# A change to a kernel

A Trainium2 kernel in raw Bass. Each change is traced through the code before it is run; then its result is given, and at the end why.

## The inputs

From the reference program:

~~~python
D_MODEL = 1024
BATCH = 1
SEQ = 256
DEPTH = 2
GRID_W = 64
CTX_LEN = 256
N_MIXERS = 2
EPS = 1e-6
N_MOD = 6
M_HEADS = 8
M_DK = 64
M_DV = 128
M_CHUNK = 64
M_CONV = 3
M_F_BIAS = 3.5
H_HEADS = 8
H_DK = 128
H_DV = 128
H_CHUNK = 32
FFN_HIDDEN = 2816
N_EXPERTS = 8
TOP_K = 2
EXPERT_HIDDEN = 2816
F32 = jnp.float32
kernel_name = 'hybrid_mlstm_hgrn2_moe_dit'
_drawn_inputs = setup_inputs
def setup_inputs(seed: int = 0) -> dict:
    key = jax.random.key(seed)
    keys = jax.random.split(key, 24)
    D = D_MODEL
    n_even = (DEPTH + 1) // 2
    n_odd = DEPTH // 2
    m_in = 2 * M_HEADS * M_DK + 2 * M_HEADS * M_DV + 4 * M_HEADS
    h_in = 3 * H_HEADS * H_DK + 2 * H_HEADS * H_DV
    def nrm(k, shape, scale):
        return jax.random.normal(k, shape, jnp.float32) * scale
    gate_offset = jnp.tile(jnp.array([0.0, M_F_BIAS, 0.0, M_F_BIAS], jnp.float32)[:, None], (1, M_HEADS))
    return {
        'x': nrm(keys[0], (BATCH, SEQ, D), 1.0),
        'c': nrm(keys[1], (BATCH, D), 1.0),
        'ctx': nrm(keys[2], (BATCH, CTX_LEN, D), 1.0),
        'c_ctx': nrm(keys[3], (D,), 1.0),
        'mod_w': nrm(keys[4], (DEPTH, D, N_MOD * D), 0.5 * D ** -0.5),
        'mod_b': nrm(keys[5], (DEPTH, N_MOD * D), 0.02),
        'norm_g': 1.0 + nrm(keys[6], (DEPTH, 4, D), 0.1),
        'm_w_in': nrm(keys[7], (n_even, D, m_in), D ** -0.5),
        'm_b_gate': gate_offset + nrm(keys[8], (n_even, 4, M_HEADS), 0.5),
        'm_w_conv': nrm(keys[9], (n_even, M_CONV, 2 * M_HEADS * M_DK), M_CONV ** -0.5),
        'm_g_head': 1.0 + nrm(keys[10], (n_even, M_HEADS * M_DV), 0.1),
        'm_w_out': nrm(keys[11], (n_even, M_HEADS * M_DV, D), (M_HEADS * M_DV) ** -0.5),
        'h_w_in': nrm(keys[12], (n_odd, D, h_in), D ** -0.5),
        'h_b_f': nrm(keys[13], (n_odd, 2, H_HEADS * H_DK), 0.1),
        'h_lb_raw': nrm(keys[14], (n_odd, 2, H_HEADS * H_DK), 1.0),
        'h_g_head': 1.0 + nrm(keys[15], (n_odd, H_HEADS * H_DV), 0.1),
        'h_w_out': nrm(keys[16], (n_odd, H_HEADS * H_DV, D), (H_HEADS * H_DV) ** -0.5),
        'f_w_gu': nrm(keys[17], (n_even, D, 2 * FFN_HIDDEN), D ** -0.5),
        'f_w_down': nrm(keys[18], (n_even, FFN_HIDDEN, D), FFN_HIDDEN ** -0.5),
        'e_w_router': nrm(keys[19], (n_odd, D, N_EXPERTS), D ** -0.5),
        'e_b_router': nrm(keys[20], (n_odd, N_EXPERTS), 0.01),
        'e_w_gu': nrm(keys[21], (n_odd, N_EXPERTS, D, 2 * EXPERT_HIDDEN), D ** -0.5),
        'e_w_down': nrm(keys[22], (n_odd, N_EXPERTS, EXPERT_HIDDEN, D), EXPERT_HIDDEN ** -0.5),
    }
def setup_inputs(seed=0):
    import zlib
    import numpy as np
    out = dict(_drawn_inputs(seed))
    spreads = {}
    factors = {'h_b_f': 2.876, 'e_b_router': 8.0}
    for name, (base, spread) in spreads.items():
        noise = np.random.default_rng([zlib.crc32(name.encode()), seed]).standard_normal(out[name].shape)
        drawn = base * np.exp(spread * noise) if base else spread * noise
        out[name] = jnp.asarray(drawn.astype(out[name].dtype))
    for name, factor in factors.items():
        out[name] = (out[name] * factor).astype(out[name].dtype)
    return out
~~~

## The kernel

This version passes the check below. Parts that the changes do not touch are left out, as marked.

~~~python
from contextlib import ExitStack
import concourse.bass as bass
from concourse import mybir
from concourse.alu_op_type import AluOpType as ALU
F32 = mybir.dt.float32
F32R = mybir.dt.float32r
I32 = mybir.dt.int32
U8 = mybir.dt.uint8
ACT = mybir.ActivationFunctionType
AX = mybir.AxisListType
P = 128
D = 1024
# ... lines 13 to 38 left out
E_N = 352
E_TILES = FFN // E_N
# ... lines 41 to 54 left out
class WeightStream:
    def __init__(self, ring, loaded):
        self.ring, self.loaded = ring, loaded
        self.parts, self.value, self.sent = [], [], 0
        self.count = [0] * RING
# ... lines 60 to 63 left out
    def add(self, *parts):
        n = len(self.parts)
        self.parts.append(parts)
        self.count[n % RING] += 16 * len(parts)
        self.value.append(self.count[n % RING])
# ... lines 69 to 119 left out
class Background:
# ... lines 121 to 157 left out
    def load_gain(self, sp, q):
        layer, m = self.MODS[q]
        gain = self.k.a["norm_g"][layer, 1 if m == 2 else 3:2 if m == 2 else 4, :].to_broadcast([P, D])
        for j in self.streams(q):
            sp.dma_start(self.k.gate[:, m // 3, j, :], gain).then_inc(self.gain_in, 16)
    def op(self, dve, i, n):
        q, c = i // KD, i % KD
        streams = self.streams(q)
        j = streams[n]
        if n == 0:
            dve.wait_ge(self.loaded[i % BG_RING], 16 * (i // BG_RING + 1))
        if c == 0:
            if n == 0:
                dve.wait_ge(self.bias_in, 16 * (q + 1))
                if q in self.ACC_BEFORE:
                    dve.wait_ge(self.summed, self.first_step[self.ACC_BEFORE[q] + 1])
        else:
            dve.wait_ge(self.used, self.ops_through(i - 1) - len(streams) + n + 1)
        self.nc.vector.scalar_tensor_tensor(out=self.acc[q][j], in0=self.slot(i), scalar=self.k.c_cols[:, c, j:j + 1],
                                            in1=self.bias_rows[q] if c == 0 else self.acc[q][j],
                                            op0=ALU.mult, op1=ALU.add).then_inc(self.used, 1)
    def item(self, dve, i):
        for n in range(len(self.streams(i // KD))):
            self.op(dve, i, n)
    def sum(self, pe, q, n, bank, taken):
        k, streams = self.k, self.streams(q)
        pe.wait_ge(self.used, self.first_op[q + 1])
        if taken:
            pe.wait_ge(self.taken, taken)
        if self.is_gate(q):
            j, half = streams[n // 2], n % 2
            last = self.nc.tensor.matmul(k.ps[:, bank, :], k.ones[:, :], self.acc[q][j][:, half * HALF:(half + 1) * HALF],
                                         start=True, stop=True)
        else:
            for j in streams:
                for c in range(KD):
                    last = self.nc.tensor.matmul(k.ps[:, bank, 2 * c + j:2 * c + j + 1], self.acc[q][j][:, c * P:(c + 1) * P],
                                                 k.ones[:, 0:1], start=True, stop=True)
        last.then_inc(self.summed, 1)
    def take(self, dve, q, n, bank):
        k, streams = self.k, self.streams(q)
        layer, m = self.MODS[q]
        dve.wait_ge(self.summed, self.first_step[q] + n + 1)
        if self.is_gate(q):
            dve.wait_ge(self.gain_in, 16 * self.gains_before[q + 1])
            j, half = streams[n // 2], n % 2
            gate = k.gate[:, m // 3, j, half * HALF:(half + 1) * HALF]
            self.nc.vector.tensor_tensor(gate, gate, k.ps[:, bank, :], ALU.mult).then_inc(self.taken, 1)
        else:
            j0, j1 = streams[0], streams[-1] + 1
            self.nc.vector.tensor_copy(k.mod_cols[:, m, :, j0:j1],
                                       k.ps[:, bank, 0:2 * KD].rearrange("p (c j) -> p c j", j=2)[:, :, j0:j1]).then_inc(self.taken, 1)
    def scale(self, dve, q):
# ... lines 211 to 216 stand in the diff
                                            in1=gain.unsqueeze(2).to_broadcast([P, KD, 2]), op0=ALU.add, op1=ALU.mult)
FIRST = 4
BANK_ORDER = (0, 1, 5, 6, 7, 2, 3, 4)
def opening(k):
    nc, a = k.nc, k.a
    c_in, rows_in, small_in = k.sem("c_in"), k.sem("rows_in"), k.sem("small_in")
    made, same_made, iota_made = k.sem("ones_made"), k.sem("same_made"), k.sem("iota_made")
    silu_done, lb_done, turned, c_turned = k.sem("silu_done"), k.sem("lb_done"), k.sem("rows_turned"), k.sem("c_turned")
    own, lb_ready, c_ready, cols_kept = k.sem("setup_chain"), k.sem("lb_ready"), k.sem("c_ready"), k.sem("cols_kept")
    first_in = [k.sem(f"first_in{n}") for n in range(FIRST)]
# ... lines 227 to 233 left out
    with nc.Block() as block:
# ... lines 235 to 251 left out
        def _(pool):
            pool.memset(k.ones[:, :], 1.0).then_inc(made, 1)
            pool.wait_ge(made, 1)
            pool.affine_select(out=k.ident[:, :], in_=k.ones[:, :], compare_op=ALU.is_equal, fill=0.0, base=0,
                               pattern=[[-1, P]], channel_multiplier=1).then_inc(made, 1)
            pool.affine_select(out=k.before[:, :], in_=k.ones[:, :], compare_op=ALU.is_gt, fill=0.0, base=0,
                               pattern=[[1, P]], channel_multiplier=-1).then_inc(made, 1)
            pool.affine_select(out=k.after[:, :], in_=k.ones[:, :], compare_op=ALU.is_gt, fill=0.0, base=0,
# ... lines 260 to 262 left out
            for i in range(8):
                size, n = 2 ** i, P // 2 ** i
                view = same[:, i, :].rearrange("p (b l) -> p b l", l=size)
                pool.affine_select(out=view, in_=k.ones[:, :].rearrange("p (b l) -> p b l", l=size),
# ... lines 267 to 273 left out
        def _(act):
# ... lines 275 to 302 left out
            nc.scalar.activation(k.rms[:, 0:NT], k.ssq[:, 0:NT], ACT.Sqrt, bias=k.eps[:, 0:1], scale=1.0 / D).then_inc(root, 1)
# ... lines 304 to 306 left out
            for n, c in enumerate(BANK_ORDER):
                if n % 2:
                    act.wait_ge(tok_turned, n + 1)
                    for j in range(2):
                        nc.scalar.activation(k.u_raw[:, c, j * 256:(j + 1) * 256], k.ps[:, c, j * 256:(j + 1) * 256], ACT.Identity,
                                             bias=k.mod_cols[:, 0, c, j:j + 1], scale=k.mod_scale[:, 0, c, j:j + 1])
        @block.tensor
        def _(pe):
            pe.wait_ge(made, 2)
            pe.wait_ge(silu_done, 1)
            nc.tensor.transpose(k.ps[:, 1, 0:16], k.crows[0:16, :], k.ident[0:16, 0:16]).then_inc(c_turned, 1)
            pe.wait_ge(rows_in, 112)
            nc.tensor.transpose(k.ps[:, 0, 0:120], k.vrows[0:120, :], k.ident[0:120, 0:120])
            nc.tensor.transpose(k.ps[:, 0, 128:144], k.brows[0:16, :], k.ident[0:16, 0:16])
            nc.tensor.transpose(k.ps[:, 0, 256:288], k.crows[0:32, :], k.ident[0:32, 0:32]).then_inc(turned, 1)
            def turn_row(n):
                pe.wait_ge(row_copied, n + 1)
                for c in range(4):
                    at = (4 * n + c) * 2
                    last = nc.tensor.matmul(k.ps[:, 4, at:at + 2], rows[0:2, n % 2, c * P:(c + 1) * P], k.ident[0:2, 0:2],
# ... lines 327 to 339 left out
            def turn_tokens(c):
                for i in range(NT):
                    last = nc.tensor.transpose(k.ps[:, c, i * P:(i + 1) * P], k.tok[:, i, c * P:(c + 1) * P], k.ident[:, :])
# ... lines 343 to 353 left out
        def _(dve):
# ... lines 355 to 367 left out
            for g, (src, dst) in enumerate(((0, 0), (16, 8), (8, 0), (24, 8))):
                nc.vector.tensor_copy(k.gate_sel[0:32, g, dst:dst + 8], k.ident[0:32, src:src + 8])
# ... lines 370 to 385 left out
            nc.vector.tensor_tensor(k.mod_cols[:, 0:2, :, :],
                                    k.ps[:, 4, 0:4 * KD].rearrange("p (m c j) -> p m c j", m=2, j=2),
                                    k.bias_col[:, 0:2 * KD].rearrange("p (m c) -> p m c", m=2).unsqueeze(3).to_broadcast([P, 2, KD, 2]),
# ... lines 389 to 398 left out
def norm_in(k, name, which, tiles, column_major=False, u_cols=None):
    u_cols = k.u_cols if u_cols is None else u_cols
# ... lines 401 to 403 left out
    t0, t1 = tiles[0], tiles[-1] + 1
    streams = [j for j in range(2) if 2 * j in tiles]
# ... lines 406 to 412 left out
    with nc.Block() as block:
        @block.scalar
        def _(act):
            for i in tiles:
                nc.scalar.activation(k.tok[:, i, :], k.resid[:, i, :], ACT.Square,
                                     accum_out=k.ssq[:, i:i + 1]).then_inc(squared, 1)
            act.wait_ge(squared, len(tiles))
            nc.scalar.activation(k.rms[:, t0:t1], k.ssq[:, t0:t1], ACT.Sqrt, bias=k.eps[:, 0:1],
                                 scale=1.0 / D).then_inc(root, 1)
            for c in range(1, KD, 2):
                act.wait_ge(turned, c + 1)
                for j in streams:
                    src, dst = views(c, j)
                    nc.scalar.activation(dst, src, ACT.Identity, bias=k.mod_cols[:, 3 * which, c, j:j + 1],
                                         scale=k.mod_scale[:, which, c, j:j + 1])
        @block.vector
        def _(dve):
            dve.wait_ge(root, 1)
            nc.vector.reciprocal(k.rstd[:, t0:t1], k.rms[:, t0:t1]).then_inc(recip, 1)
            dve.wait_ge(recip, 1)
            for i in tiles:
                nc.vector.tensor_scalar(k.tok[:, i, :], k.resid[:, i, :], k.rstd[:, i:i + 1], None,
                                        ALU.mult).then_inc(normed, 1)
            for c in range(0, KD, 2):
                dve.wait_ge(turned, c + 1)
                for j in streams:
                    src, dst = views(c, j)
                    nc.vector.tensor_scalar(dst, src, k.mod_scale[:, which, c, j:j + 1],
# ... lines 441 to 446 stand in the diff
                    last = nc.tensor.transpose(k.ps[:, c, i * P:(i + 1) * P], k.tok[:, i, c * P:(c + 1) * P], k.ident[:, :])
                    if i == tiles[-1]:
                        last.then_inc(turned, 1)
def residual_scalar(k, act, r, tiles, copies, summed=None):
    nc = k.nc
    if copies:
        for n, i in enumerate(tiles):
            act.wait_ge(r.ready, r.ready_value(i, 0))
            nc.scalar.activation(k.tok[:, i, 0:HALF], k.ps[:, r.bank(i, 0), :], ACT.Copy).then_inc(r.copied_a, 1)
    for n, i in enumerate(tiles):
        if copies:
            act.wait_ge(r.copied_a, n + 1)
# ... lines 459 to 463 left out
        nc.scalar.activation(k.rms[:, i:i + 1], k.ssq[:, i:i + 1], ACT.Sqrt, bias=k.eps[:, 0:1],
                             scale=1.0 / D).then_inc(r.root, 1)
def residual_vector(k, dve, r, tiles, which, copies):
    nc = k.nc
    if copies:
        for n, i in enumerate(tiles):
            dve.wait_ge(r.ready, r.ready_value(i, 1))
            nc.vector.tensor_copy(k.tok[:, i, HALF:D], k.ps[:, r.bank(i, 1), :]).then_inc(r.copied_b, 1)
    chain = Chain(dve, r.chain)
    for n, i in enumerate(tiles):
# ... lines 474 to 478 left out
def residual_sems(k, name, bank, ready_value):
    r = Names()
    r.bank, r.ready_value = bank, ready_value
    r.ready, r.copied_a, r.copied_b = k.sem(name + "_ready"), k.sem(name + "_copied_a"), k.sem(name + "_copied_b")
    r.squared, r.root, r.chain, r.added = (k.sem(f"{name}_{n}") for n in ("squared", "root", "chain", "added"))
    return r
class Pieces:
    def __init__(self, k, name, u0, kinds, jobs, ready, high, low):
# ... lines 487 to 491 left out
        self.count = 4 * len(kinds)
# ... lines 493 to 503 left out
    def done(self, p):
        if self.by_rows(p) and p % 4 < 3:
            return self.rows_used, sum(self.by_rows(i) and i % 4 < 3 for i in range(p + 1))
        return self.ready, (self.jobs[p // 4][-1] if self.by_rows(p) else self.jobs[p // 4][p % 4]) + 1
    def split_high(self, act, p):
        if p >= self.count:
# ... lines 510 to 515 left out
    def split_low(self, dve, p):
        if p >= self.count:
# ... lines 518 to 533 left out
def mlstm_in(k):
# ... lines 535 to 544 left out
    bg = k.bg
    items_at = {r: r - 5 if r < 13 else r - 8 for r in (*range(5, 13), *range(16, 24))}
    loads_at = {r: r - 3 if r < 13 else r - 6 for r in (*range(5, 13), *range(16, 24))}
    with nc.Block() as block:
# ... lines 549 to 560 left out
        def _(pe):
# ... lines 562 to 601 left out
            for r in range(24):
# ... lines 603 to 609 left out
                                                start=False, stop=True)
                    last.then_inc(picked, 1)
                if r == 14:
                    for n, bank in enumerate((5, 6, 7, 0)):
                        bg.sum(pe, 0, n, bank, 0)
                if r == 20:
                    pe.wait_ge(bg.taken, bg.first_step[1])
                    pe.wait_ge(scan_ready, 1)
                    for q, src in enumerate((k.scan_a, k.scan_a_rev, k.scan_e, k.scan_e_rev)):
                        for i in range(NT):
# ... lines 620 to 625 stand in the diff
                act.wait_ge(picked, 1)
                nc.scalar.activation(k.scan_t[0:16, :], k.ps[0:16, 7, :], ACT.Abs, bias=k.gate_bias[0:16, 1:2]).then_inc(act_own, 1)
                act.wait_ge(act_own, 1)
                nc.scalar.activation(k.scan_t[0:16, :], k.scan_t[0:16, :], ACT.Exp, scale=-1.0).then_inc(act_own, 1)
                act.wait_ge(act_own, 2)
                nc.scalar.activation(k.scan_t[0:16, :], k.scan_t[0:16, :], ACT.Ln, bias=1.0).then_inc(scan_input, 1)
            def copy(r):
                if r < 8:
                    act.wait_ge(conv_done, r + 1)
                    nc.scalar.activation(k.qk[:, r, :], pre[:, (r % 2) * HALF:(r % 2 + 1) * HALF], ACT.Silu).then_inc(job_copied, 1)
# ... lines 636 to 644 left out
            for r in range(24):
# ... lines 646 to 656 left out
                if r == 15:
                    act.wait_ge(exp_ready, 1)
                    nc.scalar.activation(k.scan_e[0:16, :], k.scan_e[0:16, :], ACT.Exp, scale=-1.0).then_inc(act_own, 1)
        @block.vector
        def _(dve):
# ... lines 662 to 680 left out
            for r in range(8):
# ... lines 682 to 697 left out
                if r in items_at:
                    bg.item(dve, items_at[r])
            for r in range(8, 18):
                w.split_low(dve, r + 2)
                if r == 15:
                    for n, bank in enumerate((5, 6, 7, 0)):
                        bg.take(dve, 0, n, bank)
                if r in items_at:
                    bg.item(dve, items_at[r])
# ... lines 707 to 711 left out
            for r in range(18, 24):
                w.split_low(dve, r + 2)
                bg.item(dve, items_at[r])
# ... lines 715 to 719 left out
SEEN = {0: [(0, 4), (1, 4), (2, 4), (3, 4)], 1: [(0, 4), (0, 4), (2, 3), (2, 4)]}
SOURCES = {0: [[0], [0, 1], [0, 1, 2], [0, 1, 2, 3]], 1: [[0, 1], [1], [0, 1, 2, 3], [0, 1, 3]]}
def mlstm_heads(k):
# ... lines 723 to 732 left out
    with nc.Block() as block:
# ... lines 734 to 738 left out
        def _(pe):
            def scores(h):
# ... lines 741 to 743 left out
                for j in range(NT):
                    bank, col = score_cols(j)
                    t0 = 0 if j < 2 else 256
                    last = nc.tensor.matmul(k.ps[:, bank, col + t0:col + T], k.qk[base:base + 64, 4 + h // 2, j * P:(j + 1) * P],
                                            k.qk[base:base + 64, h // 2, t0:T], start=True, stop=True)
                last.then_inc(scored, 1)
            def spread_m(n):
# ... lines 751 to 754 left out
                nc.tensor.matmul(k.ps[:, 3 + d, :], k.ident[0:16, 8 * d + h:8 * d + h + 1].to_broadcast([16, P]),
                                 src[0:16, :], start=True, stop=True).then_inc(spread, 1)
            def values(n):
                h, d = n // 2, n % 2
                pe.wait_ge(masked, n + 1)
                if n:
                    pe.wait_ge(summed, n)
                for i in range(NT):
                    js = SOURCES[d][i]
                    for m, j in enumerate(js):
                        last = nc.tensor.matmul(k.ps[:, 5 + i // 2, (i % 2) * 256:(i % 2) * 256 + DV + 1],
# ... lines 766 to 775 stand in the diff
                    spread_m(n)
# ... lines 777 to 782 stand in the diff
            for n in range(turns):
                h, d = n // 2, n % 2
                act.wait_ge(spread, n + 1)
                for j in range(NT):
                    t0, t1 = (x * P for x in SEEN[d][j])
                    if n:
                        act.wait_ge(probs, 4 * (n - 1) + j + 1)
                    nc.scalar.activation(decay[:, j, t0:t1], k.ps[:, 3 + d, t0:t1], ACT.Exp, scale=-1.0,
                                         bias=k.a_cols[:, j, 8 * d + h:8 * d + h + 1]).then_inc(weighed, 1)
        @block.vector
        def _(dve):
            chain = Chain(dve, own)
            def weigh(n):
# ... lines 796 to 799 left out
                for j in range(NT):
                    t0, t1 = (x * P for x in SEEN[d][j])
                    bank, col = score_cols(j)
                    dve.wait_ge(weighed, 4 * n + j + 1)
                    nc.vector.scalar_tensor_tensor(out=prob[:, n % 2, j, t0:t1], in0=k.ps[:, bank, col + t0:col + t1],
                                                   scalar=SHIFT, in1=decay[:, j, t0:t1], op0=ALU.mult,
                                                   op1=ALU.mult).then_inc(probs, 1)
            def finish(n):
                h, d = n // 2, n % 2
                dve.wait_ge(turn_done, n + 1)
                out = k.ps[:, 5:7, :].rearrange("p b (i c) -> p (b i) c", i=2)
                den = k.den[:, n % 2, :]
                chain.link(nc.vector.tensor_tensor(den, out[:, :, DV], k.e_cols[:, :, 8 * d + h], ALU.max))
                chain.link(nc.vector.scalar_tensor_tensor(out=den, in0=out[:, :, DV], scalar=-1.0, in1=den,
                                                          op0=ALU.mult, op1=ALU.max))
                chain.link(nc.vector.reciprocal(den, den))
                if n >= 2:
                    dve.wait_ge(added, n // 2)
                nc.vector.tensor_tensor(part[:, d, :].rearrange("p (i c) -> p i c", i=NT), out[:, :, 0:DV],
                                        den.unsqueeze(2).to_broadcast([P, NT, DV]), ALU.mult).then_inc(summed, 1)
            for n in range(turns):
# ... lines 821 to 827 stand in the diff
        @block.gpsimd
        def _(pool):
            def add(h):
                pool.wait_ge(summed, 2 * h + 2)
                hv = k.tok[:, :, h * DV:(h + 1) * DV]
                pool.tensor_tensor(hv, part[:, 0, :].rearrange("p (i c) -> p i c", i=NT),
                                   part[:, 1, :].rearrange("p (i c) -> p i c", i=NT), ALU.add).then_inc(added, 1)
            for n in range(turns):
                d = n % 2
                pool.wait_ge(probs, 4 * n + 4)
                flat = k.u_area[:, d * NT * T:(d + 1) * NT * T]
                diag = bass.AP(flat.tensor, flat.offset, [list(flat.ap[0]), [T + P, NT], [1, P]])
                sign = 1 if d == 0 else -1
                pool.affine_select(out=diag, in_=diag, compare_op=ALU.is_ge, fill=0.0, base=0,
# ... lines 842 to 845 left out
def mixer_out(k, name, unit, tiles, gain0, gate_of, column_major, last_mod=None):
    nc, s, u0 = k.nc, k.stream, k.plan[unit]
    n_t = len(tiles)
    t0 = tiles[0]
    squared, rooted, normed = k.sem(name + "_hsq"), k.sem(name + "_hroot"), k.sem(name + "_hnormed")
    turned, cols_copied, own = k.sem(name + "_hturned"), k.sem(name + "_hcols"), k.sem(name + "_hown")
    r = residual_sems(k, name + "_res", lambda i, half: 4 * half + i,
                      lambda i, half: (n_t if half == 0 else n_t + 1 + i - t0))
    w = Pieces(k, name, u0, ["rows"] * 2, [range(n_t), range(n_t, 2 * n_t)], r.ready, k.out_parts[:2], k.out_parts[2:])
    width = n_t * P
    col0 = t0 * P
# ... lines 857 to 859 left out
    with nc.Block() as block:
# ... lines 861 to 864 left out
        def _(act):
            for n, i in enumerate(tiles):
                nc.scalar.activation(k.sq[:, n, :], k.tok[:, i, :], ACT.Square).then_inc(squared, 1)
            for n in range(n_t):
                act.wait_ge(own, n + 1)
                nc.scalar.activation(sums_of(n), sums_of(n), ACT.Sqrt, bias=k.eps[:, 0:1], scale=1.0 / DV).then_inc(rooted, 1)
            for h in range(HEADS):
                act.wait_ge(cols_copied, h + 1)
                nc.scalar.activation(k.u_high[:, h, col0:col0 + width], h_cols[:, h, col0:col0 + width], ACT.Copy).then_inc(w.u_high_done, 1)
                if h in split_behind:
                    w.split_high(act, split_behind.index(h))
            for p in range(len(split_behind), w.count):
                w.split_high(act, p)
            residual_scalar(k, act, r, tiles, True)
        @block.vector
        def _(dve):
            def low(h):
                dve.wait_ge(w.u_high_done, h + 1)
# ... lines 883 to 891 stand in the diff
                                        op=ALU.add, axis=AX.X).then_inc(own, 1)
            for n, i in enumerate(tiles):
                dve.wait_ge(rooted, n + 1)
                nc.vector.reciprocal(sums_of(n), sums_of(n)).then_inc(own, 1)
                dve.wait_ge(own, n_t + n + 1)
                nc.vector.tensor_tensor(k.tok[:, i, :].rearrange("p (h c) -> p h c", h=HEADS),
                                        k.tok[:, i, :].rearrange("p (h c) -> p h c", h=HEADS),
                                        sums_of(n).unsqueeze(2).to_broadcast([P, HEADS, DV]),
                                        ALU.mult).then_inc(normed, 1)
            for h in range(HEADS):
                dve.wait_ge(turned, h + 1)
                src, gate, dst = k.ps[:, 4 + h % 4, 0:width], gate_of(h), h_cols[:, h, col0:col0 + width]
                if column_major:
                    src = src.rearrange("p (w r) -> p r w", r=GRID_H)
                    gate = gate.rearrange("p (w r) -> p r w", r=GRID_H)
                    dst = dst.rearrange("p (r w) -> p r w", r=GRID_H)
                nc.vector.scalar_tensor_tensor(out=dst, in0=src, scalar=k.vcol[:, gain0 + h:gain0 + h + 1], in1=gate,
                                               op0=ALU.mult, op1=ALU.mult).then_inc(cols_copied, 1)
                if h:
# ... lines 911 to 916 stand in the diff
            residual_vector(k, dve, r, tiles, 0, True)
        @block.tensor
        def _(pe):
            def turn(h):
                if h >= 4:
                    pe.wait_ge(cols_copied, h - 3)
                for n, i in enumerate(tiles):
# ... lines 924 to 931 stand in the diff
            if last_mod is not None:
                pe.wait_ge(k.bg.taken, k.bg.first_step[last_mod + 1])
            for p in range(w.count):
                half, q = p // 4, p % 4
                pe.wait_ge(w.low_done, p + 1)
                wh, wl = w.parts(p)
                for n, i in enumerate(tiles):
                    for m in range(2):
                        c = 2 * q + m
                        pe.wait_ge(w.u_low_done, HEADS if half else c + 1)
                        hh, hl = (x[:, c, i * P:(i + 1) * P] for x in (k.u_high, k.u_low))
                        out = k.ps[:, 4 * half + i, :]
                        nc.tensor.matmul(out, hh, wh[:, m, :], start=(c == 0), stop=False)
                        nc.tensor.matmul(out, hh, wl[:, m, :], start=False, stop=False)
                        last = nc.tensor.matmul(out, hl, wh[:, m, :], start=False, stop=(c == KD - 1))
                    if q == 3:
                        last.then_inc(r.ready, 1)
                if q < 3:
                    last.then_inc(w.rows_used, 1)
# ... lines 951 to 956 stand in the diff
    units = [c // 2 + -(-c // 4) for c in chunks]
    per = 3 * F_GROUP
    last_g = len(chunks) - 1
    assert all(c == F_GROUP for c in chunks[:-1]) and units[0] % RING == 0 and per % W_BUFS == 0
    u_high, u_low = k.sem("f_u_high"), k.sem("f_u_low")
    high_done, low_done, used = k.sem("f_high_done"), k.sem("f_low_done"), k.sem("f_used")
    silu_ready, mult_done = k.sem("f_silu_ready"), k.sem("f_mult_done")
    hid_high, hid_low = k.sem("f_hid_high"), k.sem("f_hid_low")
    y_ready, y_added, zeroed = k.sem("f_y_ready"), k.sem("f_y_added"), k.sem("f_zeroed")
    r = residual_sems(k, "f_res", None, None)
# ... lines 967 to 988 left out
    bg = k.bg
# ... lines 990 to 994 left out
    with nc.Block() as block:
        @block.sync
        def _(sp):
# ... lines 998 to 1000 left out
            for at in range(sum(3 * c for c in chunks)):
# ... lines 1002 to 1009 left out
        def _(pe):
            pe.nop().then_inc(used, W_BUFS)
            def group(g, c):
                for p in range(2 * c):
                    q, side = p // 2, p % 2
                    bank = 2 * (q % 3) + side
                    if q < 3:
                        pe.wait_ge(y_added, g * 8 + (bank + 1))
# ... lines 1018 to 1021 left out
                    for m in range(KD):
                        if p == 0:
                            pe.wait_ge(u_low, m + 1)
                        nc.tensor.matmul(k.ps[:, bank, :], wh[:, m, :], k.u_high[:, m, :], start=(m == 0), stop=False)
                        nc.tensor.matmul(k.ps[:, bank, :], wh[:, m, :], k.u_low[:, m, :], start=False, stop=False)
                        last = nc.tensor.matmul(k.ps[:, bank, :], wl[:, m, :], k.u_high[:, m, :], start=False, stop=(m == KD - 1))
                    last.then_inc(used, 1)
                    if (g, p) in SUMS:
                        m, steps_banks, taken = SUMS[g, p]
                        pe.wait_ge(y_added, (g + 1) * 8)
                        for n, bank in steps_banks:
                            bg.sum(pe, m, n, bank, taken)
                for f in range(c):
# ... lines 1035 to 1038 left out
                    for i in range(NT):
                        if f == 0 and i < 3:
                            pe.wait_ge(mult_done, g * F_GROUP + (2 + max(q for q in range(c) if q % 3 == i) + 1))
                        elif f == 0 and g:
                            pe.wait_ge(bg.taken, bg.first_step[5 if g == 1 else 7])
                        hh, hl = (h[:, f, i * P:(i + 1) * P] for h in (k.fh_high, k.fh_low))
                        for half in range(2):
                            cols = slice(half * HALF, (half + 1) * HALF)
                            out = k.ps[:, 2 * i + half, :]
                            nc.tensor.matmul(out, hh, wh[:, cols], start=(f == 0), stop=False)
                            nc.tensor.matmul(out, hh, wl[:, cols], start=False, stop=False)
                            last = nc.tensor.matmul(out, hl, wh[:, cols], start=False, stop=(f == c - 1))
# ... lines 1051 to 1058 stand in the diff
                    post(g, c, p)
                if p + W_BUFS < 3 * c:
                    split(g, c, p + W_BUFS)
                elif g < last_g:
                    split(g + 1, chunks[g + 1], p + W_BUFS - 3 * c)
                if p < 3 * c - 1:
                    post(g, c, p)
        @block.scalar
        def _(act):
            def split(g, c, p):
                n, first = unit_of(c, p)
# ... lines 1070 to 1089 left out
            residual_scalar(k, act, r, range(NT), False, lambda n: act.wait_ge(y_added, 8 * (last_g + 1) + 2 * (n + 1)))
# ... lines 1091 to 1095 left out
        def _(dve):
            dve.nop().then_inc(y_added, 8)
# ... lines 1098 to 1101 left out
            def post(g, c, p):
# ... lines 1103 to 1112 left out
                elif p == 3 * c - 1:
                    for b in range(8):
# ... lines 1115 to 1119 left out
                        nc.vector.tensor_tensor(y, y, k.ps[:, b, :], ALU.add).then_inc(y_added, 1)
            def post_and_mod(g, c, p):
# ... lines 1122 to 1127 left out
                if (g, p - 1) in SUMS:
                    m, steps_banks, _ = SUMS[g, p - 1]
                    for n, bank in steps_banks:
                        bg.take(dve, m, n, bank)
                if (g, p) == (2, 4):
                    bg.scale(dve, 5)
# ... lines 1134 to 1142 left out
def hgrn_in(k):
    nc, s, u0 = k.nc, k.stream, k.plan["h_in"]
    ready, copied_a, copied_v = k.sem("hi_ready"), k.sem("hi_copied_a"), k.sem("hi_copied_v")
# ... lines 1146 to 1160 left out
    bg = k.bg
    items_at = {p: 62 + p if p < 10 else 60 + p for p in (*range(2, 10), *range(12, 20))}
    def freed(n):
        return (copied_a, sum(by_act[:n + 1])) if by_act[n] else (copied_v, n + 1 - sum(by_act[:n + 1]))
# ... lines 1165 to 1168 left out
    with nc.Block() as block:
        @block.sync
        def _(sp):
            sp.dma_start(bias_row, k.a["h_b_f"].rearrange("o a n -> o (a n)")).then_inc(lb_in, 16)
            sp.dma_start(lb, k.a["h_lb_raw"].rearrange("o a n -> o (a n)").to_broadcast([P, 2 * D])).then_inc(lb_in, 16)
            bg.load_gain(sp, 9)
            for i in (64, 65):
                bg.load(sp, i)
            for p in range(4 * units):
                if p % 4 == 1:
                    s.send(sp, u0 + p // 4 + 1 + RING)
                if p in items_at and items_at[p] + 2 < 80:
                    bg.load(sp, items_at[p] + 2)
        @block.tensor
# ... lines 1183 to 1188 stand in the diff
                    bg.sum(pe, 8, 0, 7, bg.first_step[8])
                elif p in (22, 23):
                    bg.sum(pe, 9, p - 22, 7, bg.first_step[9] + p - 22)
                pe.wait_ge(w.low_done, p + 1)
                wh, wl = w.parts(p)
                chunks = range(2 * q, 2 * q + 2) if w.by_rows(p) else range(KD)
                for n in (jobs_of[u] if w.by_rows(p) else jobs_after(p)):
                    _, kind, i = jobs[n]
                    rows = kind in ("f_row", "v")
                    out = k.ps[:, n % BANKS, 0:HALF if rows else LAT]
                    if chunks[0] == 0 and n >= BANKS:
                        pe.wait_ge(*freed(n - BANKS))
                    for c in chunks:
# ... lines 1202 to 1212 left out
                        if kind == "f_row" and c == KD - 1:
                            nc.tensor.matmul(out, k.ones[0:1, :], bias_row[0:1, u * HALF:(u + 1) * HALF], start=False, stop=False)
# ... lines 1215 to 1220 left out
        def _(act):
            def take(n):
                u, kind, i = jobs[n]
                if not by_act[n]:
                    return
                act.wait_ge(ready, n + 1)
                if kind == "f_row":
                    dst = k.f_rows[:, i, u * HALF:(u + 1) * HALF]
                    nc.scalar.activation(dst, k.ps[:, n % BANKS, :], ACT.Sigmoid).then_inc(copied_a, 1)
                elif kind == "f_col":
                    c = (u % 2) * 4 + i
                    col = (u // 2) * KD + c
                    nc.scalar.activation(k.f_cols[:, u // 2, c, :], k.ps[:, n % BANKS, 0:LAT], ACT.Sigmoid,
                                         bias=k.vcol[:, 104 + col:105 + col]).then_inc(copied_a, 1)
                else:
                    c = (u - 8) * 4 + i
                    nc.scalar.activation(k.g_cols(c), k.ps[:, n % BANKS, 0:LAT], ACT.Sigmoid).then_inc(copied_a, 1)
# ... lines 1238 to 1240 left out
            for p in range(4 * units):
                for n in jobs_after(p):
                    take(n)
# ... lines 1244 to 1253 left out
        def _(dve):
            chain = Chain(dve, own)
            def take(n):
                u, kind, i = jobs[n]
                if kind == "f_row":
                    dve.wait_ge(*freed(n))
                    f = k.f_rows[:, i, u * HALF:(u + 1) * HALF]
                    kk = k.k_rows[:, i, u * HALF:(u + 1) * HALF]
                    chain.link(nc.vector.scalar_tensor_tensor(out=kk, in0=f, scalar=-1.0, in1=lb[:, u * HALF:(u + 1) * HALF],
                                                              op0=ALU.add, op1=ALU.mult))
                    chain.link(nc.vector.tensor_tensor(f, f, kk, ALU.subtract))
                    chain.link(nc.vector.tensor_scalar(kk, f, -1.0, 1.0, ALU.mult, ALU.add))
                    nc.vector.tensor_scalar(f, f, 2.0 ** -63, None, ALU.max).then_inc(f_made, 2)
                elif kind == "f_col":
                    dve.wait_ge(*freed(n))
                    c = (u % 2) * 4 + i
                    col = (u // 2) * KD + c
                    f = k.f_cols[:, u // 2, c, :]
                    nc.vector.tensor_scalar(f, f, k.lb_rest[:, col:col + 1], k.lb_col[:, col:col + 1], ALU.mult, ALU.add)
                elif kind == "v":
                    dve.wait_ge(ready, n + 1)
                    nc.vector.tensor_copy(k.v_rows[:, i, (u - 4) * HALF:(u - 3) * HALF], k.ps[:, n % BANKS, :]).then_inc(copied_v, 1)
                elif kind == "q":
                    dve.wait_ge(ready, n + 1)
                    nc.vector.tensor_copy(k.q_cols[:, (u - 6) * 4 + i, :], k.ps[:, n % BANKS, 0:LAT]).then_inc(copied_v, 1)
            w.split_u_low(dve)
            bg.take(dve, 7, 0, 7)
# ... lines 1281 to 1287 left out
            for p in range(4 * units):
# ... lines 1289 to 1293 left out
                for n in jobs_after(p):
                    take(n)
                if banks_first:
                    w.split_low(dve, p + 2)
                if p in items_at:
                    bg.item(dve, items_at[p])
                if p == 12:
                    bg.take(dve, 8, 0, 7)
                    bg.scale(dve, 8)
                if p in (22, 23):
                    bg.take(dve, 9, p - 22, 7)
def hgrn_state(k):
# ... lines 1306 to 1310 left out
    with nc.Block() as block:
        @block.tensor
        def _(pe):
            for n, (d, half, i) in enumerate(jobs):
# ... lines 1315 to 1320 left out
                if other:
                    last = nc.tensor.matmul(k.ps[:, n % 4, :], k.ones[:, :], k.f_rows[:, 1 - i, cols], start=False, stop=True)
# ... lines 1323 to 1349 left out
def hgrn_pairs(k):
# ... lines 1351 to 1364 left out
    with nc.Block() as block:
        @block.tensor
        def _(pe):
            for level in range(-1, LEVELS + 1):
                for g in range(2):
# ... lines 1370 to 1379 left out
                    for i in range(2):
                        bank = (n % 4) * 2 + i
                        for q in range(G):
                            h = G * g + q
                            out = k.ps[:, bank, q * P:(q + 1) * P]
# ... lines 1385 to 1394 left out
        def _(dve):
# ... lines 1396 to 1399 left out
            def take(level, g):
                n = (level + 1) * 2 + g
                for i in range(2):
                    bank = (n % 4) * 2 + i
                    dve.wait_ge(paired, 2 * n + i + 1)
                    src = k.ps[:, bank, :].rearrange("p (h t) -> p h t", h=G)
                    near, cross = k.pair_near[:, g, i, :, :], k.pair_cross[:, g, i, :, :]
                    if level < 0:
                        nc.vector.tensor_tensor(near, src, k.ident[:, :].unsqueeze(1).to_broadcast([P, G, P]),
                                                ALU.mult).then_inc(taken, 1)
                    elif level < LEVELS:
                        dve.wait_ge(taken, 2 * (n - 2) + i + 1)
                        nc.vector.copy_predicated(near, k.level_mask[:, level, :].unsqueeze(1).to_broadcast([P, G, P]),
                                                  src).then_inc(taken, 1)
                    else:
                        nc.vector.tensor_copy(cross, src).then_inc(taken, 1)
            def grow(level, g):
# ... lines 1417 to 1424 left out
                for d in range(2):
                    side = halves(q_f, d, g, size)[1 - d]
                    nc.vector.tensor_tensor(side, side, end_of(d, g, size)[d].to_broadcast([P, n_blocks(size), size]),
                                            ALU.mult).then_inc(q_grown, 1)
            turns = [(level, g) for level in range(-1, LEVELS) for g in range(2)]
            for n, (level, g) in enumerate(turns):
                if level >= 0:
                    grow(level, g)
                if n:
                    take(*turns[n - 1])
            take(*turns[-1])
            for g in range(2):
                take(LEVELS, g)
# ... lines 1438 to 1456 left out
        def _(pool):
# ... lines 1458 to 1464 left out
            for level in range(LEVELS):
                size = 2 ** level
                for g in range(2):
# ... lines 1468 to 1473 left out
                    for d in range(2):
                        side = halves(k_f, d, g, size)[d]
                        end = end_of(d, g, size)[1 - d]
                        pool.tensor_tensor(side, side, end.to_broadcast([P, n_blocks(size), size]),
# ... lines 1478 to 1511 left out
def routing(k):
# ... lines 1513 to 1517 left out
    per = lambda v: v.to_broadcast([P, 2, EXPERTS])
    with nc.Block() as block:
        @block.tensor
        def _(pe):
            for i in range(2):
# ... lines 1523 to 1525 left out
                last = nc.tensor.matmul(k.ps[:, 0, i * 8:i * 8 + 8], k.ones[0:1, :], k.b_router[0:1, :], start=False, stop=True)
# ... lines 1527 to 1529 left out
            nc.tensor.matmul(k.ps[:, 1, 8:16], k.ones[:, :], SEL[:, 0, :], start=True, stop=False)
            nc.tensor.matmul(k.ps[:, 1, 8:16], k.before[:, :], SEL[:, 1, :], start=False, stop=True)
            nc.tensor.matmul(k.ps[:, 1, 16:24], k.ones[:, :], SEL[:, 0, :], start=True, stop=False)
            nc.tensor.matmul(k.ps[:, 1, 16:24], k.ones[:, :], SEL[:, 1, :], start=False, stop=True).then_inc(placed, 1)
# ... lines 1534 to 1572 left out
def experts(k):
# ... lines 1574 to 1600 left out
        m, n, _ = piece_shape(p)
# ... lines 1602 to 1607 left out
    with nc.Block() as block:
# ... lines 1609 to 1629 left out
        def _(pe):
# ... lines 1631 to 1657 left out
            def turn_places(it, adds, e):
                pe.wait_ge(S.added, adds + 3)
                for i in range(2):
                    nc.tensor.transpose(k.ps[:, 6, i * P:(i + 1) * P], k.places[:, i, :], k.ident[:, :])
# ... lines 1662 to 1665 left out
            def turn_hidden(it, g):
                m = min(4, FC - 4 * g)
                tiles = min(E_TILES, -(-(4 * g + m) * P // E_N))
                pe.wait_ge(S.hid_done, it * E_TILES + tiles + 2)
# ... lines 1670 to 1673 left out
                for q in range(m):
                    f = 4 * g + q
                    last = nc.tensor.transpose(k.ps[:, 7 - g % 2, q * P:(q + 1) * P], k.e_hid[:, f * P:(f + 1) * P],
                                               k.ident[:, :])
# ... lines 1678 to 1714 left out
        def _(act):
# ... lines 1716 to 1729 left out
            def y_high(pieces, half):
                act.wait_ge(S.used, pieces + E_BUFS)
                nc.scalar.activation(k.ey_high[:, half * HALF:(half + 1) * HALF], k.ps[:, 4 + half, :], ACT.Copy,
                                     scale=k.list_weight[:, 0:1]).then_inc(S.y_high, 1)
            with act.Fori(0, n) as ps_:
                act.wait_ge(S.scattered, ps_ * 34 + 1)
                nc.scalar.activation(k.place_cols[:, :], k.slot_no[:, :], ACT.Copy, scale=0.0)
                nc.scalar.activation(k.list_weight[:, 0:1], k.slot_no[:, 0:1], ACT.Copy, scale=0.0).then_inc(S.pcleared, 1)
# ... lines 1738 to 1767 left out
        def _(dve):
# ... lines 1769 to 1781 left out
            def take(m):
                dve.wait_ge(S.gathered, m + 1)
                for c in range(KD):
                    last = nc.vector.tensor_scalar(k.list_raw[:, c, :], k.ps[:, 4 + c // 4, (c % 4) * P:(c % 4 + 1) * P],
                                                   k.mod_scale[:, 1, c, 1:2], k.mod_cols[:, 3, c, 1:2], ALU.mult, ALU.add)
                last.then_inc(S.list_made, 1)
# ... lines 1788 to 1795 left out
            def y_low(count, half):
                dve.wait_ge(S.y_high, count)
# ... lines 1798 to 1800 left out
            def add(count, half):
                for i in range(2):
                    dve.wait_ge(S.scattered, count + i + 2)
                    part = k.acc[:, i, half * HALF:(half + 1) * HALF]
                    nc.vector.tensor_tensor(part, part, k.ps[:, 6 + i, :], ALU.add).then_inc(S.added, 1)
            with dve.Fori(0, n) as ps_:
                find(ps_, 0)
                take(ps_ * 9)
                list_low(ps_ * 9)
                with dve.Fori(0, EXPERTS) as e:
# ... lines 1811 to 1815 left out
                    for p in range(PIECES):
# ... lines 1817 to 1825 left out
                        if p == 22:
                            take(ps_ * 9 + e + 1)
# ... lines 1828 to 1842 left out
def finish(k):
# ... lines 1844 to 1846 left out
    with nc.Block() as block:
        @block.gpsimd
        def _(pool):
            for i in range(2):
                pool.tensor_copy(k.tok[:, 2 + i, :], k.acc[:, i, :]).then_inc(r.copied_a, 1)
        @block.scalar
        def _(act):
            act.wait_ge(r.copied_a, 2)
            residual_scalar(k, act, r, (2, 3), False)
        @block.vector
        def _(dve):
            dve.wait_ge(r.copied_a, 2)
# ... lines 1859 to 1865 left out
def hybrid_mlstm_hgrn2_moe(nc, a, out, stages=99):
    with ExitStack() as stack:
# ... lines 1868 to 1882 left out
        k.ones, k.ident, k.before, k.after = (sb(n, [P, P]) for n in ("ones", "ident", "before", "after"))
# ... lines 1884 to 1954 left out
        k.ps = stack.enter_context(nc.psum_tensor("ps", [P, 8, HALF], F32))
# ... lines 1956 to 1959 left out
        k.bg = Background(k, lambda name: stack.enter_context(nc.semaphore(name)))
        near, far = ({j: bg_area[:, (2 + j) * D:(3 + j) * D] for j in range(2)}, {j: k.ex[:, (2 + j) * D:(3 + j) * D] for j in range(2)})
        k.bg.acc = {q: far if q in (4, 6) else {1: near[0]} if q >= 7 else near for q in range(10)}
        k.bias_zero = k.gate[:, 1, 0, :]
        k.bg.bias_rows = {q: k.bias_zero if q < 3 else k.junk if q < 8 else near[1] for q in range(10)}
# ... lines 1965 to 2029 left out
~~~

## The check

Each version is built for the chip and then run in the instruction-level simulator with its race detector on. The run must end, and the outputs must be finite and agree with the reference within bounds. A version can fail by a data race, a semaphore race, a deadlock, NaN or inf, wrong values, a read of memory that it has not written, or a refusal by the build. The simulator fills memory that was never written with NaN and refuses most reads of bytes that still belong to an earlier tile.

## Change 1, to the kernel above

~~~diff
--- before.py
+++ after.py
@@ -211,6 +211,9 @@
         layer, m = self.MODS[q]
         dve.wait_ge(self.taken, self.first_step[q + 1])
         mod_scale(self.k, layer, m // 3)
+def keep_active(k, bank, count):
+    for _ in range(count):
+        k.nc.tensor.matmul(k.ps[:, bank, 0:256], k.ident[:, :], k.ones[:, 0:1].to_broadcast([P, 256]), start=True, stop=True)
 def mod_scale(k, layer, which):
     gain = k.vcol[:, (layer * 4 + 2 * which) * KD:(layer * 4 + 2 * which + 1) * KD]
     return k.nc.vector.scalar_tensor_tensor(out=k.mod_scale[:, which, :, :], in0=k.mod_cols[:, 1 + 3 * which, :, :], scalar=1.0,
@@ -441,6 +444,7 @@
                                             k.mod_cols[:, 3 * which, c, j:j + 1], ALU.mult, ALU.add)
         @block.tensor
         def _(pe):
+            keep_active(k, 0, 2 * len(tiles) + 2)
             for n, i in enumerate(tiles):
                 pe.wait_ge(normed, n + 1)
                 for c in range(KD):
@@ -620,6 +624,7 @@
                             n = (q * NT + i) * 16
                             last = nc.tensor.transpose(k.ps[:, 0, n:n + 16], src[0:16, i * P:(i + 1) * P], k.ident[0:16, 0:16])
                     last.then_inc(cols_ready, 1)
+            keep_active(k, 6, 6)
         @block.scalar
         def _(act):
             def gates():
@@ -766,10 +771,10 @@
                                                 prob[:, n % 2, j, i * P:(i + 1) * P], k.vaug[:, j, h, 0:DV + 1],
                                                 start=(m == 0), stop=(m == len(js) - 1))
                 last.then_inc(turn_done, 1)
+            keep_active(k, 7, 4)
             scores(0)
             spread_m(0)
             spread_m(1)
-            k.bg.sum(pe, 1, 0, 7, 0)
             for n in range(turns):
                 if n % 2 == 0 and n:
                     scores(n // 2)
@@ -777,6 +782,8 @@
                     spread_m(n + 1)
                 if n:
                     values(n - 1)
+                if n == 4:
+                    k.bg.sum(pe, 1, 0, 7, 0)
             values(turns - 1)
         @block.scalar
         def _(act):
@@ -821,7 +828,7 @@
                 weigh(n)
                 if n:
                     finish(n - 1)
-                else:
+                if n == 6:
                     k.bg.take(dve, 1, 0, 7)
                 k.bg.op(dve, 16 + n // 2, n % 2)
             finish(turns - 1)
@@ -883,9 +890,6 @@
                 cols = slice(col0, col0 + width)
                 nc.vector.tensor_tensor(k.u_low[:, h, cols], h_cols[:, h, cols], k.u_high[:, h, cols].bitcast(F32),
                                         ALU.subtract).then_inc(w.u_low_done, 1)
-            if last_mod is not None:
-                k.bg.take(dve, last_mod, 0, 0)
-                k.bg.scale(dve, last_mod)
             for n in range(n_t):
                 dve.wait_ge(squared, n + 1)
                 nc.vector.tensor_reduce(out=sums_of(n), in_=k.sq[:, n, :].rearrange("p (h c) -> p h c", h=HEADS),
@@ -911,6 +915,10 @@
                     low(h - 1)
                 if h in split_behind:
                     w.split_low(dve, split_behind.index(h))
+                if h == 3 and last_mod is not None:
+                    k.bg.take(dve, last_mod, 0, 0)
+            if last_mod is not None:
+                k.bg.scale(dve, last_mod)
             low(HEADS - 1)
             for p in range(len(split_behind), w.count):
                 w.split_low(dve, p)
@@ -924,8 +932,10 @@
                     last = nc.tensor.transpose(k.ps[:, 4 + h % 4, n * P:(n + 1) * P], k.tok[:, i, h * DV:(h + 1) * DV],
                                                k.ident[:, :])
                 last.then_inc(turned, 1)
+            keep_active(k, 0, 3 * n_t + 2)
             if last_mod is not None:
                 k.bg.sum(pe, last_mod, 0, 0, 0)
+                keep_active(k, 1, 8)
             pe.wait_ge(normed, n_t)
             for h in range(4):
                 turn(h)
@@ -951,6 +961,8 @@
                 if p < 2:
                     turn(2 * p + 4)
                     turn(2 * p + 5)
+            pe.wait_ge(r.copied_a, 1)
+            keep_active(k, t0, 5 * n_t)
 def feed_forward(k):
     nc, s, u0 = k.nc, k.stream, k.plan["f_up"]
     chunks = [min(F_GROUP, FC - f) for f in range(0, FC, F_GROUP)]
@@ -1051,8 +1063,11 @@
                             if f == c - 1 and (i, half) != (NT - 1, 1):
                                 last.then_inc(y_ready, 1)
                     last.then_inc(used, 1)
+            keep_active(k, 5, 6)
             for g, c in enumerate(chunks):
                 group(g, c)
+            pe.wait_ge(y_added, 8 * (last_g + 1) + 2)
+            keep_active(k, 0, 18)
         def steps(split, post, g, c):
             for p in range(3 * c):
                 if p == 3 * c - 1:
@@ -1183,6 +1198,7 @@
         def _(pe):
             pe.wait_ge(lb_in, 32)
             bg.sum(pe, 7, 0, 7, 0)
+            keep_active(k, 0, 6)
             for p in range(4 * units):
                 u, q = p // 4, p % 4
                 if p == 12:
~~~

### Trace

1. The hunks, in order.
- New helper `keep_active(k, bank, count)`: `count` matmuls into `k.ps[:, bank, 0:256]`, stationary `k.ident`, moving `k.ones[:, 0:1]` broadcast to 256, no increment.
- `norm_in`: bank 0, `2*len(tiles)+2` matmuls ahead of the transposes.
- `mlstm_in`: bank 6, six matmuls after the 24 jobs.
- `mlstm_heads`, PE: bank 7, four matmuls; `bg.sum(pe, 1, 0, 7, 0)` moves from before the turns to turn 4, after `values(3)`.
- `mlstm_heads`, DVE: `bg.take(dve, 1, 0, 7)` moves from turn 0 to turn 6.
- `mixer_out`, DVE: take of `last_mod` moves to h == 3, its `scale` after the head loop.
- `mixer_out`, PE: banks 0 and 1 early; at the end a wait on `r.copied_a`, then bank `t0`.
- `feed_forward`: bank 5 before the groups; bank 0 at the end after a wait on `y_added`.
- `hgrn_in`: bank 0, six matmuls after the sum of q=7.

2. The helper's operands. `k.ident` and `k.ones` are [128, 128] fp32 SBUF tensors, filled on gpsimd in `opening`, before all these calls. The output is 256 fp32, 1 KiB, inside one 2 KiB bank. The moving operand repeats one column with step 0, as a source only; `spread_m` already broadcasts a matmul operand. Nothing accumulates, since start and stop are both set. Operands are legal and written.

3. `norm_in`. Could DVE be reading bank 0 during the added writes? The reader of bank 0 is DVE at c = 0, after `dve.wait_ge(turned, c + 1)`. Transposes come later on the PE queue than the added matmuls, and the Trainium skill's page on TensorE says matmuls start and complete in program order. So `turned >= 1` also implies the added writes are over. Closed.

4. `mlstm_in`, bank 6. The printed user is `bg.sum(pe, 0, n, bank, 0)` with banks 5, 6, 7, 0 at r = 14; its reader is `bg.take` at r = 15. PE at r = 20 executes `pe.wait_ge(bg.taken, bg.first_step[1])`, four takes, before reaching the added matmuls. The bank choice of the ordinary jobs is left out. No printed access collides.

5. `mlstm_heads`, bank 7 at the start. Printed banks are 3 and 4 for spreads, 5 and 6 for values, and 7 for the sum. The scores' banks come from the omitted `score_cols`, but bank 7 had the sum's column there before. The only printed reader of bank 7 is the take, which waits for `summed`. The four added matmuls are closed.

6. The moved sum. What does it read, and who writes that afterwards? It reads `self.acc[1][j]`. The table is `far if q in (4, 6) else {1: near[0]} if q >= 7 else near`, so `acc[1]` and `acc[2]` are the same `near`: `near[0]` and `near[1]`. DVE executes `k.bg.op(dve, 16 + n // 2, n % 2)` each turn. At n = 0, i = 16, KD = 8, so q = 2, c = 0, stream 0, and the output is `acc[2][0]`, which is `near[0]`. At n = 1 the output is `near[1]`. The very buffers still awaiting the sum of q = 1 are overwritten by the first two ops.

7. Before the change, DVE at turn 0 ran `take(1, 0, 7)`, which waits for `summed >= first_step[1] + 1`; q = 1 has one step, so that is `first_step[2]`. PE had issued that sum before turn 0, needing only `used >= first_op[2]`. The take thus protected op(16, 0). Now `if n == 6` removes that wait from turns 0 to 5.

8. Does another wait in `op` protect the overwrite? For c == 0 it has
`if q in self.ACC_BEFORE: dve.wait_ge(self.summed, self.first_step[self.ACC_BEFORE[q] + 1])`.
The dictionary's contents are left out. Its name and use say it maps a modulation to the previous owner of the accumulator. For q = 2 that owner is 1, giving a wait for `summed >= first_step[2]`, five steps with q = 0's four.

9. With that entry, run both queues.
- DVE turn 0: `weigh(0)` makes `probs` 4, then op(16, 0) blocks on `summed >= 5`; the value is 4.
- PE turn 1 runs `values(0)`, waiting for `masked >= 1`, which gpsimd gives after `probs >= 4`. That passes.
- PE turn 2 runs `values(1)`, which needs `masked >= 2`, hence `probs >= 8`, hence `weigh(1)` on DVE. It also needs `summed >= 1` of the heads' own semaphore, from `finish(0)` at DVE turn 1. DVE has not left turn 0.
- The sum sits at PE turn 4 after `values(3)`, which needs `probs >= 16` from `weigh(3)`. DVE waits for PE, PE waits for DVE.
The Trainium skill's VectorE queue is strict FIFO, so no later `weigh` passes the blocked wait. This is a cycle independent of timing.

10. If instead q = 2 had no entry, is the kernel saved? No. Ops at turns 0 to 2 would replace q = 1's sums before PE reads them, and the ops at turns 3 and 4 (at turn 3 i = 17, stream 1, output `near[1]`) would be unordered with PE's reads at turn 4, whose only wait is `used >= first_op[2]`, already met. That would be a data race with damaged `mod_cols`. The entry's presence selects the form of failure, not whether one occurs.

11. Is the table likely to hold q = 2? In `hgrn_in` at p = 12, `bg.item(72)` (q = 9, c = 0) precedes `bg.take(dve, 8, 0, 7)` while q = 8 and q = 9 both use `near[0]`, so the table likely carries 9 → 8. It is thus likely a real guard of accumulator reuse; a complete guard includes 2 → 1.

12. `mixer_out`. The take at h == 3 reads bank 0, and the projection into bank 0 follows `pe.wait_ge(k.bg.taken, ...)`. DVE reaches h = 3 after `turned >= 4`, given by PE's first four turns before that wait, so no cycle here. `scale` waits on the taken count already reached. The added bank 0 and 1 matmuls precede the projection on PE. At the end, `copied_a >= 1` means ACT has read bank `t0`, `r.bank(t0, 0)`; the tail writes only there. Closed.

13. `feed_forward`. Bank 5 ahead of the groups has no earlier reader in this block. The tail waits for two additions of the last group, beyond 8 initial and 8 per earlier group: b = 0 and 1 are done, so bank 0 is free.

14. `hgrn_in`. Bank 0 is first read after a job's `ready`, later on the PE queue than the added matmuls. The take of q = 7 reads bank 7. Closed.

15. Weighing. The keep-busy matmuls close wherever their lines are printed. The move of q = 1's sum past op(16, 0) cannot be harmless, because `near` is shared. With the accumulator guard naming q = 2's predecessor, the first thing met is DVE stuck at turn 0 of `mlstm_heads` and PE stuck at `values(1)`; a race is the lesser alternative if that entry is absent. The forecast is a deadlock.

Verdict before the run: it deadlocks (chance of passing: 3 in 100).

### Result

The version deadlocked.

~~~text
DeadlockException: Deadlock detected!
simulate(): machine quiescent with 42 timeline(s) still parked — deadlock:
  core 0 I-1460: parked on SemWait { wait: SyncWait { sync_type: semaphore, id: 105, ant_name: Some("bg_used"), wait_mode: sem_ge_imm, wait_value: Some(34), wait_reg: None }, receive_overhead_ns: 0 }
  core 0 I-1495: parked on SemWait { wait: SyncWait { sync_type: semaphore, id: 160, ant_name: Some("a_probs"), wait_mode: sem_ge_imm, wait_value: Some(8), wait_reg: None }, receive_overhead_ns: 29 }
  core 0 I-1771: parked on SemWait { wait: SyncWait { sync_type: semaphore, id: 158, ant_name: Some("a_spread"), wait_mode: sem_ge_imm, wait_value: Some(3), wait_reg: None }, receive_overhead_ns: 4 }
  core 0 I-1910: parked on SemWait { wait: SyncWait { sync_type: semaphore, id: 106, ant_name: Some("bg_summed"), wait_mode: sem_ge_imm, wait_value: Some(5), wait_reg: None }, receive_overhead_ns: 7 }
[cut]
~~~

## Trying a fix

Step 9 found this cycle: `bg_summed` 5 is DVE's wait in `op(16, 0)`, and `a_probs` 8 needs `weigh(1)` behind it. The sum must precede q = 2's first op on shared `near`, so only PE's move to turn 4 is undone. The message is cut.

~~~diff
--- before.py
+++ after.py
@@ -776,4 +776,5 @@
             spread_m(0)
             spread_m(1)
+            k.bg.sum(pe, 1, 0, 7, 0)
             for n in range(turns):
                 if n % 2 == 0 and n:
@@ -783,6 +784,4 @@
                 if n:
                     values(n - 1)
-                if n == 4:
-                    k.bg.sum(pe, 1, 0, 7, 0)
             values(turns - 1)
         @block.scalar
~~~

PE issues the sum before any turn, needing only q = 1's finished ops, so `bg_summed` reaches 5 and `op(16, 0)` passes. The take stays at turn 6, and bank 7 must hold its columns until then; the scores likely fill banks 0 to 2, and the printed users take 3 to 6. A fault hidden behind this one, likeliest in the delayed take of `mixer_out`, remains possible but small. Chance of passing: 90 in 100.

The patched version passed the check.

The run confirms that the deadlock is gone and that nothing behind it fails the check; the patched version was not run on a chip. The patch cures the fault. It gives up only the sum's deferral; the added matmuls and the take at turn 6 stay, none tested alone. "the printed users take 3 to 6" omits `keep_active(k, 7, 4)`, which writes bank 7 ahead of the sum. The scores' banks were guessed.

## Why change 1 failed

The deciding rule is in the code: a wait must not need an increment that depends on later work of the same engine. Before the change, the sum stood ahead of PE's turns and `take(1, 0, 7)` ahead of the first op that reuses `near`, so the guard in `op` was already met. The Trainium skill calls VectorE strict FIFO, so a chip would hang too.

The trace in hindsight. The forecast was right. Steps 6 to 9 decided it: shared `near`, the guard in `op`, and a sum placed behind `weigh(3)`. Steps 9 and 15 misplace PE: "PE stuck at `values(1)`". At turn 2 the order is `scores(1)`, `spread_m(2)`, `spread_m(3)`, `values(1)`; ACT parked at `a_spread` 3 shows that `spread_m(2)` had not finished, so PE stood earlier, likely in `scores(1)`. The cycle is the same. Steps 8 and 11 inferred the left-out entry of `ACC_BEFORE`; the parked wait for 5 settles it, so the race of step 10 does not arise. The patched version keeps the take at turn 6, so the delay of the take was not the fault.

To carry over. When a sum that frees a shared accumulator is moved later in one engine's loop, find the first op elsewhere that reuses the accumulator, and check that the engine issuing the sum can reach it without work queued behind that op's wait.
